# A change to a kernel

A Trainium2 kernel in Tile. Each change is traced through the code before it is run; then its result is given, and at the end why.

## The inputs

From the reference program:

~~~python
D_MODEL = 1024
BATCH = 1
SEQ = 512
DEPTH = 2
D_MIX = D_MODEL
D_SGU = D_MIX // 2
SGU_GROUPS = 4
SGU_GROUP_DIM = D_SGU // SGU_GROUPS
CHUNK = 128
D_ATTN = D_MIX - D_SGU
N_HEADS = 4
HEAD_DIM = D_ATTN // N_HEADS // 2
V_HEAD_DIM = 2 * HEAD_DIM
ROT_DIM = HEAD_DIM // 4
ROPE_THETA = 500000.0
Q_BLOCK = 128
D_FF = 2816
CONV_WIDTH = 3
EPS = 1e-6
D_IN = 2 * D_SGU + 3 * D_ATTN
kernel_name = "hybrid_sgu_diffattn_convffn"
_first_inputs = setup_inputs
_narrow_inputs = setup_inputs
~~~

The reference program's inputs, by name, type and shape:

~~~text
x: float32 [1, 512, 1024]
positions: int32 [1, 512]
attn_norm: float32 [2, 1024]
w_in: float32 [2, 1024, 2560]
sgu_v_norm: float32 [2, 512]
sgu_w_spatial: float32 [2, 4, 128, 128]
sgu_b_spatial: float32 [2, 4, 128]
lambda_q1: float32 [2, 64]
lambda_k1: float32 [2, 64]
lambda_q2: float32 [2, 64]
lambda_k2: float32 [2, 64]
subln_gain: float32 [2, 128]
w_out: float32 [2, 1024, 1024]
ffn_norm: float32 [2, 1024]
w_up: float32 [2, 1024, 5632]
conv_w: float32 [2, 3, 5632]
conv_b: float32 [2, 5632]
w_down: float32 [2, 2816, 1024]
final_norm: float32 [1024]
~~~

## The kernel

This version passes the check below. Parts that the changes do not touch are left out, as marked.

~~~python
import math
from collections import deque
from contextlib import ExitStack
from functools import partial
import numpy as np
import concourse.bass as bass
import concourse.tile as tile
from concourse import mybir
from concourse._compat import with_exitstack
from concourse.masks import make_identity
F32 = mybir.dt.float32
F32R = mybir.dt.float32r
BF16 = mybir.dt.bfloat16
I32 = mybir.dt.int32
AF = mybir.ActivationFunctionType
ALU = mybir.AluOpType
PSUM = bass.MemoryType.PSUM
P = 128
S = 512
D = 1024
KD = D // P
NT = S // P
DEPTH = 2
D_SGU = 512
NG = 4
NH = 4
HD = 64
ROT = 16
HALF = ROT // 2
D_FF = 2816
NF = D_FF // P
EPS = 1e-6
THETA = 500000.0
FF_SPLIT = (12, 10)
HEAD_LATE = 6
MIX_AT = (9, 10, 12, 13)
NEG = -1e30
C_AN = 0
C_FN = C_AN + DEPTH * KD
C_LN = C_FN + DEPTH * KD
C_CW = C_LN + KD
C_CB = C_CW + DEPTH * 2 * NF * 3
C_SL = C_CB + DEPTH * 2 * NF
C_VN = C_SL + DEPTH
N_PAR = C_VN + DEPTH * NG
def _pieces():
    out, rest = [], 2.0 * math.pi
    for _ in range(4):
        e = math.floor(math.log2(rest))
        q = 2.0 ** (e - 11)
        c = math.floor(rest / q) * q
        out.append(c)
        rest -= c
    return out
TWO_PI = _pieces()
MAGIC = 1.5 * 2.0**23
@with_exitstack
def trunk(ctx: ExitStack, tc, a, out):
    nc = tc.nc
    pool = lambda name, bufs, **kw: ctx.enter_context(tc.tile_pool(name=name, bufs=bufs, **kw))
    cp = pool("cp", 1)
    wp = pool("wp", 3)
# ... lines 63 to 67 left out
    ps_mm = pool("ps_mm", 4, space=PSUM)
    ps_sc = pool("ps_sc", 2, space=PSUM)
    ps_tr = pool("ps_tr", 2, space=PSUM)
    def slot(name):
        return sp.tile([P, S], F32R, tag="s", name=name)
    def fslot(name):
        return sp.tile([P, S], F32, tag="s", name=name)
    def tmp(name, n=S):
        return tp.tile([P, 514], F32, tag="t", name=name)[:, :n]
    def mm_bank(name):
        return ps_mm.tile([P, S], F32, tag="mm", name=name)
    def tr_bank(name):
        return ps_tr.tile([P, S], F32, tag="tr", name=name)
    pinned = [False]
    last = {}
    order = mybir.DependencyInfo(mybir.DependencyClass.NoSync, mybir.DependencyReason.DATA)
    def pin(i):
        if pinned[0]:
            i = i.ins
            if i.engine in last:
                tc.add_manual_dep(i, last[i.engine], order, reason="order")
            last[i.engine] = i.name
    class Ordered:
        def __init__(self, engine):
            self.engine = engine
        def __getattr__(self, op):
            return lambda *args, **kw: pin(getattr(self.engine, op)(*args, **kw))
    pe, act, dve, gps = Ordered(nc.tensor), Ordered(nc.scalar), Ordered(nc.vector), Ordered(nc.gpsimd)
    mm, transpose = pe.matmul, pe.transpose
    hT = [cp.tile([P, S], F32, tag=f"hT{m}", name=f"hT{m}") for m in range(KD)]
    par = cp.tile([P, N_PAR], F32, name="par")
    nc.scalar.dma_start(out=par[:, :C_CW], in_=a["par"][:, :C_CW])
    warm = cp.tile([P, 1], F32, name="warm")
    dve.memset(warm, 0.0)
    act.activation(warm, warm, AF.Sin)
    zeros = cp.tile([P, S], BF16, name="zeros")
    nc.vector.memset(zeros, 0.0)
    idle = mm_bank("idle")
    for i in range(9):
        mm(idle, zeros[:, :P], zeros, start=True, stop=True)
    specs = []
    for l in range(DEPTH):
        specs += [a["w_in"][l, c] for c in range(20)]
        specs += [a["w_out"][l, c] for c in range(8)]
        for half in range(2):
            lo = 0 if half == 0 else FF_SPLIT[0] // 2
            hi = lo + FF_SPLIT[half] // 2
            specs += [a["w_up"][l, c] for c in range(4 * lo, 4 * hi)]
            for c in range(4):
                w = a["w_dn%d" % half][l, c]
                specs += [w[:, k * 256 : min(k + 4, FF_SPLIT[half]) * 256] for k in range(0, FF_SPLIT[half], 4)]
    loaded = []
    AHEAD = 2
    def block(i):
        while len(loaded) <= min(i + AHEAD, len(specs) - 1):
            j = len(loaded)
            n = specs[j].shape[-1]
            if j >= len(specs) - 6:
                loaded.append(kept(j, n))
                continue
            raw = wp.tile([P, 1024], F32, tag="raw", name=f"raw{j}")[:, :n]
            h = wp.tile([P, 1024], F32R, tag="wh", name=f"wh{j}")[:, :n]
            lo = wp.tile([P, 1024], F32R, tag="wl", name=f"wl{j}")[:, :n]
            if j < KD // 4:
                for k in range(4):
                    m = 4 * j + k
                    c = slice(k * 256, (k + 1) * 256)
                    nc.sync.dma_start(out=hT[m], in_=a["xT"][m])
                    nc.sync.dma_start(out=raw[:, c], in_=specs[j][:, c])
                    if m < 2:
                        dve.tensor_copy(h[:, c], raw[:, c])
                    norm.scaled(m)
                    if m >= 2:
                        act.copy(h[:, c], raw[:, c])
                    dve.tensor_sub(lo[:, c], raw[:, c], h.bitcast(F32)[:, c])
                    if m < 4:
                        norm.squared(m, True)
            else:
                nc.sync.dma_start(out=raw, in_=specs[j])
                act.copy(h, raw)
                mixer = j % (len(specs) // DEPTH) < 28
                eng = gps if mixer and j > 1 or j % 3 == 1 else dve
                eng.tensor_sub(lo, raw, h.bitcast(F32))
            loaded.append((h, lo))
        return loaded[i]
    def kept(j, n):
        raw = wp.tile([P, 1024], F32, tag="raw", name=f"raw{j}")[:, :n]
        nc.sync.dma_start(out=raw, in_=specs[j])
        parts = []
        for o in range(0, n, S):
            h, lo = slot(f"wh{j}_{o}"), slot(f"wl{j}_{o}")
            r = raw[:, o : o + S]
            act.copy(h, r)
            (gps if (o // S + j) % 2 else dve).tensor_sub(lo, r, h.bitcast(F32))
            parts += [(h[:, c : c + 256], lo[:, c : c + 256]) for c in (0, 256)]
        return parts
    nxt = [0]
    def next_block():
        nxt[0] += 1
        return block(nxt[0] - 1)
    def feat_step(banks, x, w, col, first, last):
        (xh, xl), (h, lo) = x, w
        for j, b in enumerate(banks):
            c = slice(col + j * P, col + j * P + P)
            mm(b, h[:, c], xh, start=first, stop=False)
            mm(b, h[:, c], xl, start=False, stop=False)
            mm(b, lo[:, c], xh, start=False, stop=last)
    def feat_gemm(banks, xs):
        for k, x in enumerate(xs):
            if k % 4 == 0:
                w = next_block()
            feat_step(banks, x, w, k % 4 * 256, k == 0, k == len(xs) - 1)
            yield
    def tok_gemm(banks, xs):
        for k, (xh, xl) in enumerate(xs):
            if k % 4 == 0:
                h, lo = next_block()
            c = slice(k % 4 * 256, (k % 4 + 1) * 256)
            last = k == len(xs) - 1
            for t in range(NT):
                ts = slice(t * P, (t + 1) * P)
                o = banks[t // 2][:, t % 2 * 256 : t % 2 * 256 + 256]
                mm(o, xh[:, ts], h[:, c], start=k == 0 and t % 2 == 0, stop=False)
                mm(o, xh[:, ts], lo[:, c], start=False, stop=False)
                mm(o, xl[:, ts], h[:, c], start=False, stop=last and t % 2 == 1)
            yield
    def run(steps, n=None):
        for i, _ in enumerate(steps):
            if due:
                due.popleft()()
            if i + 1 == n:
                break
    due = deque()
    def nothing():
        pass
    def flush():
        while due:
            due.popleft()()
    ident = cp.tile([P, P], F32, name="ident")
    make_identity(nc, ident)
    mask = cp.tile([P, S], F32, name="mask")
    gps.memset(mask, 0.0)
    gps.affine_select(
        out=mask[:, S - P :], in_=mask[:, S - P :], compare_op=ALU.is_ge, fill=NEG,
        base=0, pattern=[[-1, P]], channel_multiplier=1,
    )
    CT = cp.tile([P, S], F32, name="CT")
    ST = cp.tile([P, S], F32, name="ST")
    wides = []
    def rotary_tables():
        W = NT * HALF
        posf = sm.tile([P, NT], F32, tag="posf", name="posf", bufs=1)
        v = nc.vector
        v.tensor_copy(posf, posi)
        T = lambda n: sm.tile([P, W], F32, tag=n, name=n, bufs=1)
        r = T("rr")
        v.tensor_tensor(
            out=r.rearrange("p (t f) -> p t f", f=HALF),
            in0=posf.unsqueeze(2).to_broadcast([P, NT, HALF]),
            in1=invf.unsqueeze(1).to_broadcast([P, NT, HALF]),
            op=ALU.mult,
        )
        def turns(name, unit):
            k = T(name)
            v.tensor_scalar(k, r, 1.0 / (2.0 * math.pi) / unit, MAGIC, op0=ALU.mult, op1=ALU.add)
            v.tensor_scalar(k, k, MAGIC, unit, op0=ALU.subtract, op1=ALU.mult)
            return k
        def less(k, c):
            v.scalar_tensor_tensor(r, k, -TWO_PI[c], r, op0=ALU.mult, op1=ALU.add)
        k1 = turns("k1", 2.0**24)
        less(k1, 0)
        less(k1, 1)
        k2 = turns("k2", 2.0**12)
        less(k2, 0)
        less(k1, 2)
        less(k2, 1)
        k3 = turns("k3", 1.0)
        less(k3, 0)
        less(k3, 1)
        less(k2, 2)
        less(k3, 2)
        less(k1, 3)
        less(k2, 3)
        k4 = turns("k4", 1.0)
        less(k4, 0)
        less(k4, 1)
        less(k4, 2)
        v.tensor_scalar(r, r, math.pi, -math.pi, op0=ALU.min, op1=ALU.max)
        cs = T("cs")
        v.tensor_scalar(cs, r, -1.0, None, op0=ALU.mult)
        v.tensor_tensor(out=cs, in0=cs, in1=r, op=ALU.max)
        v.tensor_scalar(cs, cs, -1.0, math.pi / 2, op0=ALU.mult, op1=ALU.add)
        sn = T("sn")
        nc.scalar.activation(sn, r, AF.Sin)
        nc.scalar.activation(cs, cs, AF.Sin)
        for nm, src, dst, fill in (("c", cs, CT, 1.0), ("s", sn, ST, 0.0)):
            wide = tp.tile([P, 514], F32, tag="t", name=f"wide{nm}")[:, :S]
            nc.gpsimd.memset(wide, fill)
            w5 = wide.rearrange("p (t c x f) -> p t c x f", t=NT, c=2, f=HALF)
            s3 = src.rearrange("p (t f) -> p t f", f=HALF)
            for c in range(2):
                if nm == "c":
                    v.tensor_copy(w5[:, :, c, 0, :], s3)
                else:
                    v.tensor_scalar(w5[:, :, c, 0, :], s3, -1.0, None, op0=ALU.mult)
                v.tensor_copy(w5[:, :, c, 1, :], s3)
            wides.append((nm, wide, dst))
    def rotary_turn():
        for nm, wide, dst in wides:
            bank = tr_bank(f"rot{nm}")
            for t in range(NT):
                transpose(bank[:, t * P : (t + 1) * P], wide[:, t * P : (t + 1) * P], ident)
            dve.tensor_copy(dst, bank)
    SHUF = [(i + HALF if i < HALF else i - HALF if i < ROT else i) for i in range(32)]
    def rsqrt(x, n, name):
        y = sm.tile([P, n], F32, tag=f"rs{n}", name=name, bufs=4)
        t = sm.tile([P, n], F32, tag=f"rt{n}", name=f"{name}t", bufs=2)
        v = nc.vector
        v.tensor_scalar(y.bitcast(I32), x.bitcast(I32), -0.5, 1597463007.0, op0=ALU.mult, op1=ALU.add)
        v.tensor_scalar(x, x, -0.5, None, op0=ALU.mult)
        for _ in range(3):
            v.tensor_mul(t, x, y)
            v.tensor_mul(t, t, y)
            v.scalar_tensor_tensor(y, t, 1.5, y, op0=ALU.add, op1=ALU.mult)
        return y
    class Norm:
        def __init__(self, tag, gcol):
            self.tag, self.gcol = tag, gcol
            self.acc = lp.tile([P, S], F32, tag="acc", name=f"acc_{tag}", bufs=1)
            self.parts = []
        def feed(self, m):
            self.scaled(m)
            self.squared(m)
        def scaled(self, m):
            g = par[:, self.gcol + m : self.gcol + m + 1]
            h = slot(f"gh{m}_{self.tag}")
            lo = slot(f"gl{m}_{self.tag}")
            act.activation(h, hT[m], AF.Identity, scale=g)
            dve.scalar_tensor_tensor(lo, hT[m], g, h.bitcast(F32), op0=ALU.mult, op1=ALU.subtract)
            self.parts.append((h, lo))
        def squared(self, m, on_pool=False):
            sq = self.acc if m == 0 else tmp(f"sq{m}_{self.tag}")
            if on_pool:
                gps.tensor_mul(sq, hT[m], hT[m])
            else:
                act.activation(sq, hT[m], AF.Square)
            if m > 0:
                (dve if m == KD - 1 or m > 4 and self.tag == "a0" else gps).tensor_add(self.acc, self.acc, sq)
        def sums(self):
            bank = tr_bank(f"ss_{self.tag}")
            for t in range(NT):
                transpose(bank[:, t * P : (t + 1) * P], self.acc[:, t * P : (t + 1) * P], ident)
            ss = sm.tile([P, NT], F32, tag="ss", name=f"ss_{self.tag}", bufs=2)
            dve.reduce_sum(ss, bank.rearrange("p (t d) -> p t d", t=NT), axis=mybir.AxisListType.X)
            nc.vector.tensor_scalar(ss, ss, 1.0 / D, EPS, op0=ALU.mult, op1=ALU.add)
            self.rcol = rsqrt(ss, NT, f"rcol_{self.tag}")
        def rows(self):
            rb = tr_bank(f"sr_{self.tag}")
            for t in range(NT):
                transpose(
                    rb[:, t * P : (t + 1) * P], self.rcol[:, t : t + 1].to_broadcast([P, P]), ident
                )
            self.rstd = lp.tile([P, S], F32, tag="rstd", name=f"rstd_{self.tag}")
            nc.scalar.copy(self.rstd, rb)
    def split(name, src, eng=None):
        h, lo = slot(f"{name}h"), slot(f"{name}l")
        act.copy(h, src)
        (eng or dve).tensor_sub(lo, src, h.bitcast(F32))
        return h, lo
    posi = sm.tile([P, NT], I32, tag="posi", name="posi", bufs=1)
    nc.scalar.dma_start(out=posi, in_=a["pos"])
    invf = sm.tile([P, HALF], F32, tag="invf", name="invf", bufs=1)
    nc.scalar.dma_start(out=invf, in_=a["invf"].partition_broadcast(P))
    norm = Norm("a0", C_AN)
    pinned[0] = True
    block(0)
    for m in range(4, KD):
        norm.squared(m)
    rotary_tables()
    nc.sync.dma_start(out=par[:, C_CW:], in_=a["par"][:, C_CW:])
    for l in range(DEPTH):
        lam_init = 0.8 - 0.6 * float(np.exp(-0.3 * l))
        xs = norm.parts
        lamv = tmp(f"lamv{l}", 4 * HD).rearrange("p (v d) -> p v d", d=HD)
        nc.sync.dma_start(out=lamv, in_=a["lam"][l].rearrange("(v d) -> v d", d=HD).partition_broadcast(P))
        bsb = lp.tile([P, NG, P], F32, tag="bsb", name=f"bsb{l}")
        nc.sync.dma_start(out=bsb, in_=a["b_s"][l].partition_broadcast(P))
        wsp = tmp(f"wsp{l}").rearrange("p (g q) -> p g q", g=NG)
        nc.sync.dma_start(out=wsp, in_=a["w_sT"][l])
        def small():
            lpr = sm.tile([P, 2, HD], F32, tag="lpr", name=f"lpr{l}", bufs=1)
            dve.tensor_mul(lpr, lamv[:, 0::2, :], lamv[:, 1::2, :])
            lsum = sm.tile([P, 2], F32, tag="lsum", name=f"lsum{l}", bufs=1)
            dve.reduce_sum(lsum, lpr, axis=mybir.AxisListType.X)
            act.activation(lsum, lsum, AF.Exp)
            nlam = sm.tile([P, 1], F32, tag="nlam", name=f"nlam{l}", bufs=2)
            dve.tensor_sub(nlam, lsum[:, 1:2], lsum[:, 0:1])
            dve.tensor_scalar(nlam, nlam, -lam_init, None, op0=ALU.add)
            sgain = sm.tile([P, 1], F32, tag="sgain", name=f"sgain{l}", bufs=2)
            dve.tensor_scalar(sgain, par[:, C_SL + l : C_SL + l + 1], 1.0 - lam_init, None, op0=ALU.mult)
            return nlam, sgain
        ws_h = lp.tile([P, NG, P], F32R, tag="wsh", name=f"wsh{l}")
        ws_l = lp.tile([P, NG, P], F32R, tag="wsl", name=f"wsl{l}")
        def spatial():
            gps.affine_select(
                out=wsp, in_=wsp, compare_op=ALU.is_ge, fill=0.0, base=0,
                pattern=[[0, NG], [1, P]], channel_multiplier=-1,
            )
            act.copy(ws_h, wsp)
            gps.tensor_sub(ws_l, wsp, ws_h.bitcast(F32))
        qs, ks = [None] * NH, [None] * NH
        va = [lp.tile([P, NH, 2, P], F32R, tag=f"va{t}", name=f"va{t}_{l}") for t in range(NT)]
        scale = HD**-0.5
        def rope(banks, store, at, name):
            t1, sh = [None, None], [None, None]
            def turn(j):
                sh[j] = tmp(f"{name}{l}_{at + j}sh")
                dve.stream_shuffle(sh[j], banks[j], SHUF)
                t1[j] = tmp(f"{name}{l}_{at + j}t1")
                dve.tensor_mul(t1[j], banks[j], Cr)
                gps.tensor_mul(sh[j], sh[j], Sr)
                gps.tensor_add(t1[j], t1[j], sh[j])
            def part(j):
                store[at + j] = split(f"{name}{l}_{at + j}", t1[j])
            due.extend([partial(turn, 0), partial(turn, 1), partial(part, 0), partial(part, 1)])
        def queries(hp):
            banks = [mm_bank(f"q{2 * hp + j}_{l}") for j in range(2)]
            yield from feat_gemm(banks, xs)
            rope(banks, qs, 2 * hp, "q")
        def keys(hp):
            banks = [mm_bank(f"k{2 * hp + j}_{l}") for j in range(2)]
            yield from feat_gemm(banks, xs)
            rope(banks, ks, 2 * hp, "k")
        def values(hp):
            banks = [mm_bank(f"va{b}_{hp}_{l}") for b in range(2)]
            yield from tok_gemm(banks, xs)
            def view(t):
                src = banks[t // 2][:, t % 2 * 256 : t % 2 * 256 + 256].rearrange("p (h d) -> p h d", h=2)
                return src, va[t][:, 2 * hp : 2 * hp + 2], norm.rcol[:, t : t + 1]
            def high(t):
                src, dst, r = view(t)
                act.activation(dst[:, :, 0], src, AF.Identity, scale=r)
            def low(t):
                src, dst, r = view(t)
                dve.scalar_tensor_tensor(
                    dst[:, :, 1], src, r, dst.bitcast(F32)[:, :, 0], op0=ALU.mult, op1=ALU.subtract
                )
            due.extend([
                lambda: (high(0), high(1)), lambda: (low(0), low(1), high(2), high(3)), lambda: (low(2), low(3)),
            ])
        vg, us, ya, ys = [None] * 2, [None] * NG, [None] * NH, [None] * NG
        def gate_values(gp):
            banks = [mm_bank(f"vs{b}_{gp}_{l}") for b in range(2)]
            yield from tok_gemm(banks, xs)
            gs = sm.tile([P, 8], F32, tag="gs", name=f"gs{l}_{gp}", bufs=2)
            vts, sqs = [None] * 2, [None] * 2
            r = []
            def gelu(b):
                vts[b] = tmp(f"vs{l}_{gp}_{b}")
                for x in range(2):
                    c = slice(x * 256, x * 256 + 256)
                    t = 2 * b + x
                    act.activation(vts[b][:, c], banks[b][:, c], AF.Gelu_apprx_tanh, scale=norm.rcol[:, t : t + 1])
            def square(b):
                sqs[b] = tmp(f"vq{l}_{gp}_{b}")
                act.activation(sqs[b], vts[b], AF.Square)
            def sums():
                for b in range(2):
                    dve.reduce_sum(
                        gs[:, 4 * b : 4 * b + 4], sqs[b].rearrange("p (x d) -> p x d", d=P), axis=mybir.AxisListType.X
                    )
                nc.vector.tensor_scalar(gs, gs, 1.0 / P, EPS, op0=ALU.mult, op1=ALU.add)
                r.append(rsqrt(gs, 8, f"gr{l}_{gp}"))
            def normed(b):
                v3 = vts[b].rearrange("p (x d) -> p x d", d=P)
                rb = r[0][:, 4 * b : 4 * b + 4].unsqueeze(2).to_broadcast([P, 4, P])
                dve.tensor_tensor(out=v3, in0=v3, in1=rb, op=ALU.mult)
            def parts():
                vg[gp] = [split(f"vg{l}_{gp}_{b}", vts[b]) for b in range(2)]
            due.extend([
                partial(gelu, 0), partial(gelu, 1), lambda: (square(0), square(1)), sums, nothing, nothing,
                lambda: (normed(0), normed(1)), parts,
            ])
        def gates(c):
            banks = [mm_bank(f"u{2 * c + j}_{l}") for j in range(2)]
            yield from feat_gemm(banks, xs)
            def one(j):
                us[2 * c + j] = fslot(f"u{2 * c + j}_{l}")
                dve.tensor_mul(us[2 * c + j], banks[j], norm.rstd)
            due.extend([partial(one, 0), partial(one, 1)])
        def gelu(g):
            act.activation(us[g], us[g], AF.Gelu_apprx_tanh)
# ... lines 460 to 469 left out
            def biased():
                ys[g] = fslot(f"y{l}_{g}")
                dve.scalar_tensor_tensor(
                    ys[g].rearrange("p (c q) -> p c q", c=NT),
                    bm.rearrange("p (c q) -> p c q", c=NT),
                    par[:, C_VN + l * NG + g : C_VN + l * NG + g + 1],
                    bsb[:, g, :].unsqueeze(1).to_broadcast([P, NT, P]),
                    op0=ALU.mult, op1=ALU.add,
                )
            return biased
        def gated(g):
            dve.tensor_mul(ys[g], ys[g], us[g])
            ys[g] = split(f"ys{l}_{g}", ys[g])
        class Head:
            def __init__(self, h):
                self.o = tmp(f"o{l}_{h}")
                self.esum = sm.tile([P, 2, NT], F32, tag="esum", name=f"esum{l}_{h}")
                self.ssq = sm.tile([P, NT], F32, tag="ssq", name=f"ssq{l}_{h}")
        class Unit:
            def __init__(self, h, qt, head):
                self.h, self.qt, self.n, self.head = h, qt, (qt + 1) * P, head
                self.name = f"{l}_{h}_{qt}"
            def scores(self):
                (qh, ql), (kh, kl) = qs[self.h], ks[self.h]
                n = self.n
                qsl = slice(n - P, n)
                bk = [ps_sc.tile([P, S], F32, tag="sc", name=f"sc{self.name}_{c}") for c in range(2)]
                for x, y, st, en in ((qh, kh, True, False), (qh, kl, False, False), (ql, kh, False, True)):
                    for c in range(2):
                        rows = slice(c * HD, (c + 1) * HD)
                        mm(bk[c][:, :n], x[rows, qsl], y[rows, :n], start=st, stop=en)
                self.mn = sm.tile([P, 2], F32, tag="mn", name=f"mn{self.name}")
                self.p = [tmp(f"s{self.name}_{c}") for c in range(2)]
                for c in range(2):
                    dve.tensor_tensor_reduce(
                        out=self.p[c][:, :n], in0=bk[c][:, :n], in1=mask[:, S - n :], op0=ALU.add, op1=ALU.min,
                        scale=-scale, scalar=3e38, accum_out=self.mn[:, c : c + 1],
                    )
            def exps(self):
                n, qt = self.n, self.qt
                for c in range(2):
                    p = self.p[c][:, :n]
                    act.activation(
                        p, p, AF.Exp, bias=self.mn[:, c : c + 1], scale=-1.0,
                        accum_out=self.head.esum[:, c, qt : qt + 1],
                    )
            def difference(self):
                n, qt = self.n, self.qt
                e0, e1 = [self.head.esum[:, c, qt : qt + 1] for c in range(2)]
                p0, p1 = [self.p[c][:, :n] for c in range(2)]
                cf = sm.tile([P, 2], F32, tag="cf", name=f"cf{self.name}")
                nc.vector.reciprocal(cf[:, 0:1], e1)
                nc.vector.scalar_tensor_tensor(cf[:, 1:2], e0, cf[:, 0:1], nlam, op0=ALU.mult, op1=ALU.mult)
                dve.scalar_tensor_tensor(p0, p1, cf[:, 1:2], p0, op0=ALU.mult, op1=ALU.add)
            def turn(self):
                self.bt = tr_bank(f"at{self.name}")
                for kt in range(self.qt + 1):
                    ksl = slice(kt * P, (kt + 1) * P)
                    transpose(self.bt[:, ksl], self.p[0][:, ksl], ident)
            def high(self):
                n = self.n
                self.a = [ap_.tile([P, S], F32R, tag=f"aT{x}", name=f"aT{x}{self.name}") for x in "hl"]
                act.copy(self.a[0][:, :n], self.bt[:, :n])
            def low(self):
                n = self.n
                ah, al = self.a
                dve.tensor_sub(al[:, :n], self.bt[:, :n], ah.bitcast(F32)[:, :n])
            def values(self):
                ah, al = self.a
                qt = self.qt
                self.bo = tr_bank(f"av{self.name}")
                for kt in range(qt + 1):
                    ksl = slice(kt * P, (kt + 1) * P)
                    v = va[kt][:, self.h]
                    mm(self.bo[:, : 2 * P], ah[:, ksl], v.rearrange("p x d -> p (x d)"), start=kt == 0, stop=False)
                    mm(self.bo[:, :P], al[:, ksl], v[:, 0], start=False, stop=kt == qt)
                self.o = self.head.o[:, qt * P : (qt + 1) * P]
            def out(self):
                dve.reduce_sum(self.o, self.bo[:, : 2 * P].rearrange("p (x d) -> p d x", x=2), axis=mybir.AxisListType.X)
            def out_square(self):
                sq = sm.tile([P, P], F32, tag="osq", name=f"osq{self.name}", bufs=2)
                act.activation(sq, self.o, AF.Square, accum_out=self.head.ssq[:, self.qt : self.qt + 1])
            def out_rms(self):
                v, ssq = nc.vector, self.head.ssq
                r0 = sm.tile([P, NT], F32, tag="r0", name=f"r0{self.name}")
                v.reciprocal(r0, self.head.esum[:, 0])
                v.tensor_mul(ssq, ssq, r0)
                v.tensor_mul(ssq, ssq, r0)
                v.tensor_scalar(ssq, ssq, 1.0 / P, EPS, op0=ALU.mult, op1=ALU.add)
                self.r = rsqrt(ssq, NT, f"or{self.name}")
                v.tensor_mul(self.r, self.r, r0)
            def out_norm(self):
                o3 = self.head.o.rearrange("p (t d) -> p t d", t=NT)
                dve.tensor_tensor(out=o3, in0=o3, in1=self.r.unsqueeze(2).to_broadcast([P, NT, P]), op=ALU.mult)
            def out_turn(self):
                self.bt = (mm_bank if self.h < 2 else tr_bank)(f"ot{self.name}")
                for t in range(NT):
                    transpose(self.bt[:, t * P : (t + 1) * P], self.head.o[:, t * P : (t + 1) * P], ident)
            def out_high(self):
                yh, yl = ya[self.h] = slot(f"yah{self.name}"), slot(f"yal{self.name}")
                act.activation(yh, self.bt, AF.Identity, scale=sgain)
            def out_low(self):
                yh, yl = ya[self.h]
                dve.scalar_tensor_tensor(yl, self.bt, sgain, yh.bitcast(F32), op0=ALU.mult, op1=ALU.subtract)
        def products():
            yield from gate_values(0)
            yield from queries(0)
            yield from gate_values(1)
            yield from keys(0)
            yield from values(0)
            yield from queries(1)
            yield from keys(1)
            yield from values(1)
            yield from gates(0)
            yield from gates(1)
            yield from project()
        pairs = []
        def project():
            pairs.extend([mm_bank(f"wo{2 * c + j}_{l}") for j in range(2)] for c in range(2))
            for k0 in range(0, KD, 2):
                w = next_block()
                for c in range(2):
                    for k in (k0, k0 + 1):
                        x = [ya[0], ya[1], ya[2], ys[0], ys[1], ys[2], ys[3], ya[3]][k]
                        feat_step(pairs[c], x, w, (2 * c + k - k0) * 256, k == 0, k == KD - 1)
                        yield
        pinned[0] = True
        last.clear()
        steps = products()
        run(steps, 8)
        due.extend([nothing, nothing])
        run(steps, 2)
        norm.sums()
        run(steps, 3)
        norm.rows()
        run(steps, 2)
        if l == 0:
            rotary_turn()
        Cr, Sr = fslot(f"Cr{l}"), fslot(f"Sr{l}")
        dve.tensor_mul(Cr, CT, norm.rstd)
        dve.tensor_mul(Sr, ST, norm.rstd)
        run(steps, 13)
        spatial()
        run(steps, 12)
        nlam, sgain = small()
        todo = [(h, qt) for h in range(NH) for qt in range(NT)]
        units = []
        biased = []
        def at(i):
            return units[i] if 0 <= i < len(units) else None
        for i in range(len(todo) + 2):
            u0 = None
            u1, u2, u3 = at(i - 1), at(i - 2), at(i - 3)
            ot = at(i - HEAD_LATE)
            if ot and ot.qt < NT - 1:
                ot = None
            if ot:
                ot.out_turn()
# ... lines 628 to 667 left out
            if i < 8:
                run(steps, 1)
            if i == len(todo):
                gated(0)
                gelu(2)
                gelu(3)
        end = units[-1]
        end.out()
        run(steps, 1)
        gated(1)
        end.out_square()
        end.out_rms()
        run(steps, 2)
        gated(2)
        run(steps, 2)
        end.out_norm()
        gated(3)
        run(steps, 1)
        end.out_turn()
        end.out_high()
        end.out_low()
        run(steps)
        flush()
        mixed = [ya[0], ya[1], ya[2], ys[0], ys[1], ys[2], ys[3], ya[3]]
        norm = Norm(f"f{l}", C_FN + l * KD)
        def residual(c, banks):
            for j in range(2):
                m = 2 * c + j
                dve.tensor_add(hT[m], banks[j], hT[m])
                norm.feed(m)
        for c in range(2):
            residual(c, pairs[c])
        for c in range(2, 4):
            banks = [mm_bank(f"wo{2 * c + j}_{l}") for j in range(2)]
            run(feat_gemm(banks, mixed))
            residual(c, banks)
        pinned[0] = False
        xs = norm.parts
        def conv(bank, f, name):
            u = tmp(f"up_{name}", S + 2)
            gps.memset(u[:, 0:2], 0.0)
            dve.tensor_mul(u[:, 2:], bank, norm.rstd)
            w = lambda j: par[:, C_CW + (l * 2 * NF + f) * 3 + j :][:, 0:1]
            b = par[:, C_CB + l * 2 * NF + f :][:, 0:1]
            c = tmp(name)
            act.activation(c, u[:, 0:S], AF.Identity, scale=w(0), bias=b)
            for j in (1, 2):
                dve.scalar_tensor_tensor(c, u[:, j : j + S], w(j), c, op0=ALU.mult, op1=ALU.add)
            return c
        f0 = 0
        last_layer = l == DEPTH - 1
        for half in range(2):
            nf = FF_SPLIT[half]
# ... lines 721 to 757 left out
    H = S // 2
    gain = [par[:, C_LN + m : C_LN + m + 1] for m in range(KD)]
    acc = lp.tile([P, S], F32, tag="acc", name="acc_last")
    def squares(m, cs, n):
        x = hT[m][:, cs]
        sq = acc if m == 0 else tmp(f"sq{m}_{cs.start}", n)
        if n < S and m == KD - 1:
            dve.tensor_mul(sq, x, x)
        else:
            act.activation(sq, x, AF.Square)
        if m > 0:
            (dve if m > 5 else gps).tensor_add(acc[:, cs], acc[:, cs], sq)
        act.activation(x, x, AF.Identity, scale=gain[m])
    for m in range(4):
        squares(m, slice(0, S), S)
    def products(th, c, js, amid=None):
        cs = slice(th * H, th * H + H)
        bank = mm_bank(f"dl{th}_{c}_{js[0]}")
        outs = {j: bank[:, i * H : (i + 1) * H] for i, j in enumerate(js)}
        for k, (xh, xl) in enumerate(acts):
            if amid and k == 2:
                amid()
            xh, xl = xh[:, cs], xl[:, cs]
            last_k = k == len(acts) - 1
            for j in js:
                h, lo = [w[:, j * P : (j + 1) * P] for w in weights[c][k]]
                mm(outs[j], h, xh, start=k == 0 and j == js[0], stop=False)
                mm(outs[j], h, xl, start=False, stop=False)
                mm(outs[j], lo, xh, start=False, stop=last_k and j == js[-1])
        for j in js:
            m = 2 * c + j
            dve.tensor_add(hT[m][:, cs], outs[j], hT[m][:, cs])
            squares(m, cs, H)
    def columns(th):
        bank = tr_bank(f"ss_last{th}")
# ... lines 793 to 795 left out
        ss = sm.tile([P, 2], F32, tag="ss2", name=f"ss_last{th}", bufs=2)
        t = sm.tile([P, 2], F32, tag="st2", name=f"st_last{th}", bufs=2)
        r = sm.tile([P, 2], F32, tag="sr2", name=f"rcol_last{th}", bufs=2)
# ... lines 799 to 801 left out
        xm = sm.tile([P, 2], F32, tag="sm2", name=f"sm_last{th}", bufs=2)
# ... lines 803 to 808 left out
    def result(th, r):
        cs = slice(th * H, th * H + H)
        bank, other = tr_bank(f"sr_last{th}"), mm_bank(f"sc_last{th}")
# ... lines 812 to 814 left out
        rstd = lp.tile([P, H], F32, tag="rstd", name=f"rstd_last{th}")
# ... lines 816 to 837 left out
    result(1, columns(1))
def _block(w, c0, n, k0, nk):
    b = w[k0 * P : (k0 + nk) * P, c0 : c0 + n].reshape(nk, P, n)
    return b.transpose(1, 0, 2).reshape(P, nk * n)
def _feat(w, c0):
    return [_block(w, c0, 256, k, 4) for k in range(0, KD, 4)]
def _cols(v):
    return v.reshape(v.shape[0] // P, P, *v.shape[1:]).swapaxes(0, 1)
# ... lines 846 to 852 left out
        win.append([b for c in (o_v, o_q, o_v + 256, o_k, o_a, o_q + 256, o_k + 256, o_a + 256, 0, 256) for b in _feat(w, c)])
        wo = w_out[l].reshape(KD, P, D)[[4, 5, 6, 0, 1, 2, 3, 7]].reshape(D, D)
        part = lambda c, k, n: _block(wo, 256 * c, 256, k, n)
        both = lambda k: np.concatenate([part(0, k, 2), part(1, k, 2)], axis=1)
        wout.append([both(k) for k in (0, 2, 4, 6)] + [b for c in (2, 3) for b in _feat(wo, 256 * c)])
        wup.append([b for c in range(NF // 2) for o in (0, D_FF) for b in _feat(w_up[l], o + 256 * c)])
        wd0.append([_block(w_dn[l], 256 * c, 256, 0, n0) for c in range(4)])
        wd1.append([_block(w_dn[l], 256 * c, 256, n0, n1) for c in range(4)])
    par = np.concatenate(
        [_cols(i["attn_norm"][l]) for l in range(DEPTH)]
        + [_cols(i["ffn_norm"][l]) for l in range(DEPTH)]
        + [_cols(i["final_norm"])]
        + [_cols(np.ascontiguousarray(i["conv_w"][l].T)).reshape(P, -1) for l in range(DEPTH)]
        + [_cols(i["conv_b"][l]) for l in range(DEPTH)]
# ... lines 867 to 870 left out
    lam = np.stack([i["lambda_q1"], i["lambda_k1"], i["lambda_q2"], i["lambda_k2"]], axis=1)
# ... lines 872 to 883 left out
def kernel(**inputs):
# ... lines 885 to 888 left out
    for name, v in _layout({k: np.asarray(v) for k, v in inputs.items()}).items():
        v = np.ascontiguousarray(v)
        arrays[f"in_{name}"] = v
        aps[name] = nc.dram_tensor(f"in_{name}", v.shape, mybir.dt.from_np(v.dtype), kind="ExternalInput").ap()
    out = nc.dram_tensor("out_0", (KD, P, S), F32, kind="ExternalOutput").ap()
# ... lines 894 to 899 left out
~~~

## The check

Each version is built for the chip and then run in the instruction-level simulator with its race detector on. The run must end, and the outputs must be finite and agree with the reference within bounds. A version can fail by a data race, a semaphore race, a deadlock, NaN or inf, wrong values, a read of memory that it has not written, or a refusal by the build. The simulator fills memory that was never written with NaN and refuses most reads of bytes that still belong to an earlier tile. Tile gives a tile its slot at its first write; tiles of one tag take their slots in the order in which the code first writes them, while other ready work may be reordered; a deadlock over slots is found when the kernel is built.

## Change 1, to the kernel above

~~~diff
--- before.py
+++ after.py
@@ -76,6 +76,8 @@
         return tp.tile([P, 514], F32, tag="t", name=name)[:, :n]
     def mm_bank(name):
         return ps_mm.tile([P, S], F32, tag="mm", name=name)
+    def sc_bank(name):
+        return ps_sc.tile([P, S], F32, tag="sc", name=name)
     def tr_bank(name):
         return ps_tr.tile([P, S], F32, tag="tr", name=name)
     pinned = [False]
@@ -93,6 +95,7 @@
         def __getattr__(self, op):
             return lambda *args, **kw: pin(getattr(self.engine, op)(*args, **kw))
     pe, act, dve, gps = Ordered(nc.tensor), Ordered(nc.scalar), Ordered(nc.vector), Ordered(nc.gpsimd)
+    sync = Ordered(nc.sync)
     mm, transpose = pe.matmul, pe.transpose
     hT = [cp.tile([P, S], F32, tag=f"hT{m}", name=f"hT{m}") for m in range(KD)]
     par = cp.tile([P, N_PAR], F32, name="par")
@@ -117,9 +120,9 @@
                 w = a["w_dn%d" % half][l, c]
                 specs += [w[:, k * 256 : min(k + 4, FF_SPLIT[half]) * 256] for k in range(0, FF_SPLIT[half], 4)]
     loaded = []
-    AHEAD = 2
+    AHEAD = [2]
     def block(i):
-        while len(loaded) <= min(i + AHEAD, len(specs) - 1):
+        while len(loaded) <= min(i + AHEAD[0], len(specs) - 1):
             j = len(loaded)
             n = specs[j].shape[-1]
             if j >= len(specs) - 6:
@@ -128,28 +131,45 @@
             raw = wp.tile([P, 1024], F32, tag="raw", name=f"raw{j}")[:, :n]
             h = wp.tile([P, 1024], F32R, tag="wh", name=f"wh{j}")[:, :n]
             lo = wp.tile([P, 1024], F32R, tag="wl", name=f"wl{j}")[:, :n]
-            if j < KD // 4:
-                for k in range(4):
-                    m = 4 * j + k
-                    c = slice(k * 256, (k + 1) * 256)
-                    nc.sync.dma_start(out=hT[m], in_=a["xT"][m])
-                    nc.sync.dma_start(out=raw[:, c], in_=specs[j][:, c])
-                    if m < 2:
-                        dve.tensor_copy(h[:, c], raw[:, c])
-                    norm.scaled(m)
-                    if m >= 2:
-                        act.copy(h[:, c], raw[:, c])
-                    dve.tensor_sub(lo[:, c], raw[:, c], h.bitcast(F32)[:, c])
-                    if m < 4:
-                        norm.squared(m, True)
-            else:
-                nc.sync.dma_start(out=raw, in_=specs[j])
-                act.copy(h, raw)
-                mixer = j % (len(specs) // DEPTH) < 28
-                eng = gps if mixer and j > 1 or j % 3 == 1 else dve
-                eng.tensor_sub(lo, raw, h.bitcast(F32))
+            (sync if j < 6 else nc.sync).dma_start(out=raw, in_=specs[j])
+            act.copy(h, raw)
+            mixer = j % (len(specs) // DEPTH) < 28
+            eng = gps if (j > 6 if mixer else j % 3 == 1) else dve
+            eng.tensor_sub(lo, raw, h.bitcast(F32))
             loaded.append((h, lo))
         return loaded[i]
+    def opening():
+        first = [[], []]
+        for m in range(KD):
+            sync.dma_start(out=hT[m], in_=a["xT"][m])
+            c = slice(m % 2 * 256, m % 2 * 256 + 256)
+            if m % 2 == 0:
+                tiles = [(fslot(f"or{b}_{m}"), slot(f"oh{b}_{m}"), slot(f"ol{b}_{m}")) for b in range(2)]
+            for b, (r, h, lo) in enumerate(tiles):
+                spec = specs[2 * b + m // 4]
+                sync.dma_start(out=r[:, c], in_=spec[:, m % 4 * 256 : (m % 4 + 1) * 256])
+                first[b].append((h[:, c], lo[:, c]))
+            if m == 0:
+                r, h, lo = tiles[0]
+                dve.tensor_copy(h[:, c], r[:, c])
+                dve.tensor_sub(lo[:, c], r[:, c], h.bitcast(F32)[:, c])
+            norm.scaled(m)
+            for b, (r, h, lo) in enumerate(tiles):
+                if m > 0 or b > 0:
+                    act.copy(h[:, c], r[:, c])
+                    dve.tensor_sub(lo[:, c], r[:, c], h.bitcast(F32)[:, c])
+            norm.squared(m)
+            if m > 0:
+                for _ in range(2):
+                    next(rotary)
+            if m == 5:
+                loaded.extend([None] * 4)
+                AHEAD[0] = 0
+                block(4)
+        block(5)
+        AHEAD[0] = 2
+        nxt[0] = 4
+        return first
     def kept(j, n):
         raw = wp.tile([P, 1024], F32, tag="raw", name=f"raw{j}")[:, :n]
         nc.sync.dma_start(out=raw, in_=specs[j])
@@ -178,18 +198,20 @@
                 w = next_block()
             feat_step(banks, x, w, k % 4 * 256, k == 0, k == len(xs) - 1)
             yield
+    def tok_step(banks, x, w, first, last):
+        (xh, xl), (h, lo) = x, w
+        for t in range(NT):
+            ts = slice(t * P, (t + 1) * P)
+            o = banks[t // 2][:, t % 2 * 256 : t % 2 * 256 + 256]
+            mm(o, xh[:, ts], h, start=first and t % 2 == 0, stop=False)
+            mm(o, xh[:, ts], lo, start=False, stop=False)
+            mm(o, xl[:, ts], h, start=False, stop=last and t % 2 == 1)
     def tok_gemm(banks, xs):
-        for k, (xh, xl) in enumerate(xs):
+        for k, x in enumerate(xs):
             if k % 4 == 0:
                 h, lo = next_block()
             c = slice(k % 4 * 256, (k % 4 + 1) * 256)
-            last = k == len(xs) - 1
-            for t in range(NT):
-                ts = slice(t * P, (t + 1) * P)
-                o = banks[t // 2][:, t % 2 * 256 : t % 2 * 256 + 256]
-                mm(o, xh[:, ts], h[:, c], start=k == 0 and t % 2 == 0, stop=False)
-                mm(o, xh[:, ts], lo[:, c], start=False, stop=False)
-                mm(o, xl[:, ts], h[:, c], start=False, stop=last and t % 2 == 1)
+            tok_step(banks, x, (h[:, c], lo[:, c]), k == 0, k == len(xs) - 1)
             yield
     def run(steps, n=None):
         for i, _ in enumerate(steps):
@@ -217,8 +239,9 @@
     def rotary_tables():
         W = NT * HALF
         posf = sm.tile([P, NT], F32, tag="posf", name="posf", bufs=1)
-        v = nc.vector
+        v = dve
         v.tensor_copy(posf, posi)
+        yield
         T = lambda n: sm.tile([P, W], F32, tag=n, name=n, bufs=1)
         r = T("rr")
         v.tensor_tensor(
@@ -227,42 +250,46 @@
             in1=invf.unsqueeze(1).to_broadcast([P, NT, HALF]),
             op=ALU.mult,
         )
+        yield
         def turns(name, unit):
             k = T(name)
             v.tensor_scalar(k, r, 1.0 / (2.0 * math.pi) / unit, MAGIC, op0=ALU.mult, op1=ALU.add)
+            yield
             v.tensor_scalar(k, k, MAGIC, unit, op0=ALU.subtract, op1=ALU.mult)
+            yield
             return k
         def less(k, c):
             v.scalar_tensor_tensor(r, k, -TWO_PI[c], r, op0=ALU.mult, op1=ALU.add)
-        k1 = turns("k1", 2.0**24)
-        less(k1, 0)
-        less(k1, 1)
-        k2 = turns("k2", 2.0**12)
-        less(k2, 0)
-        less(k1, 2)
-        less(k2, 1)
-        k3 = turns("k3", 1.0)
-        less(k3, 0)
-        less(k3, 1)
-        less(k2, 2)
-        less(k3, 2)
-        less(k1, 3)
-        less(k2, 3)
-        k4 = turns("k4", 1.0)
-        less(k4, 0)
-        less(k4, 1)
-        less(k4, 2)
+            yield
+        k1 = yield from turns("k1", 2.0**24)
+        yield from less(k1, 0)
+        yield from less(k1, 1)
+        k2 = yield from turns("k2", 2.0**12)
+        yield from less(k2, 0)
+        yield from less(k1, 2)
+        yield from less(k2, 1)
+        k3 = yield from turns("k3", 1.0)
+        yield from less(k3, 0)
+        yield from less(k3, 1)
+        yield from less(k2, 2)
+        yield from less(k3, 2)
+        yield from less(k1, 3)
+        yield from less(k2, 3)
+        k4 = yield from turns("k4", 1.0)
+        yield from less(k4, 0)
+        yield from less(k4, 1)
+        yield from less(k4, 2)
         v.tensor_scalar(r, r, math.pi, -math.pi, op0=ALU.min, op1=ALU.max)
         cs = T("cs")
         v.tensor_scalar(cs, r, -1.0, None, op0=ALU.mult)
         v.tensor_tensor(out=cs, in0=cs, in1=r, op=ALU.max)
         v.tensor_scalar(cs, cs, -1.0, math.pi / 2, op0=ALU.mult, op1=ALU.add)
         sn = T("sn")
-        nc.scalar.activation(sn, r, AF.Sin)
-        nc.scalar.activation(cs, cs, AF.Sin)
+        act.activation(sn, r, AF.Sin)
+        act.activation(cs, cs, AF.Sin)
         for nm, src, dst, fill in (("c", cs, CT, 1.0), ("s", sn, ST, 0.0)):
             wide = tp.tile([P, 514], F32, tag="t", name=f"wide{nm}")[:, :S]
-            nc.gpsimd.memset(wide, fill)
+            gps.memset(wide, fill)
             w5 = wide.rearrange("p (t c x f) -> p t c x f", t=NT, c=2, f=HALF)
             s3 = src.rearrange("p (t f) -> p t f", f=HALF)
             for c in range(2):
@@ -305,14 +332,11 @@
             act.activation(h, hT[m], AF.Identity, scale=g)
             dve.scalar_tensor_tensor(lo, hT[m], g, h.bitcast(F32), op0=ALU.mult, op1=ALU.subtract)
             self.parts.append((h, lo))
-        def squared(self, m, on_pool=False):
+        def squared(self, m):
             sq = self.acc if m == 0 else tmp(f"sq{m}_{self.tag}")
-            if on_pool:
-                gps.tensor_mul(sq, hT[m], hT[m])
-            else:
-                act.activation(sq, hT[m], AF.Square)
+            act.activation(sq, hT[m], AF.Square)
             if m > 0:
-                (dve if m == KD - 1 or m > 4 and self.tag == "a0" else gps).tensor_add(self.acc, self.acc, sq)
+                (dve if m == KD - 1 or self.tag == "a0" else gps).tensor_add(self.acc, self.acc, sq)
         def sums(self):
             bank = tr_bank(f"ss_{self.tag}")
             for t in range(NT):
@@ -340,20 +364,18 @@
     nc.scalar.dma_start(out=invf, in_=a["invf"].partition_broadcast(P))
     norm = Norm("a0", C_AN)
     pinned[0] = True
-    block(0)
-    for m in range(4, KD):
-        norm.squared(m)
-    rotary_tables()
-    nc.sync.dma_start(out=par[:, C_CW:], in_=a["par"][:, C_CW:])
+    rotary = rotary_tables()
+    first = opening()
+    sync.dma_start(out=par[:, C_CW:], in_=a["par"][:, C_CW:])
     for l in range(DEPTH):
         lam_init = 0.8 - 0.6 * float(np.exp(-0.3 * l))
         xs = norm.parts
         lamv = tmp(f"lamv{l}", 4 * HD).rearrange("p (v d) -> p v d", d=HD)
-        nc.sync.dma_start(out=lamv, in_=a["lam"][l].rearrange("(v d) -> v d", d=HD).partition_broadcast(P))
+        sync.dma_start(out=lamv, in_=a["lam"][l].rearrange("(v d) -> v d", d=HD).partition_broadcast(P))
         bsb = lp.tile([P, NG, P], F32, tag="bsb", name=f"bsb{l}")
-        nc.sync.dma_start(out=bsb, in_=a["b_s"][l].partition_broadcast(P))
+        sync.dma_start(out=bsb, in_=a["b_s"][l].partition_broadcast(P))
         wsp = tmp(f"wsp{l}").rearrange("p (g q) -> p g q", g=NG)
-        nc.sync.dma_start(out=wsp, in_=a["w_sT"][l])
+        sync.dma_start(out=wsp, in_=a["w_sT"][l])
         def small():
             lpr = sm.tile([P, 2, HD], F32, tag="lpr", name=f"lpr{l}", bufs=1)
             dve.tensor_mul(lpr, lamv[:, 0::2, :], lamv[:, 1::2, :])
@@ -390,8 +412,10 @@
             def part(j):
                 store[at + j] = split(f"{name}{l}_{at + j}", t1[j])
             due.extend([partial(turn, 0), partial(turn, 1), partial(part, 0), partial(part, 1)])
+        def query_banks(hp):
+            return [mm_bank(f"q{2 * hp + j}_{l}") for j in range(2)]
         def queries(hp):
-            banks = [mm_bank(f"q{2 * hp + j}_{l}") for j in range(2)]
+            banks = query_banks(hp)
             yield from feat_gemm(banks, xs)
             rope(banks, qs, 2 * hp, "q")
         def keys(hp):
@@ -416,9 +440,8 @@
                 lambda: (high(0), high(1)), lambda: (low(0), low(1), high(2), high(3)), lambda: (low(2), low(3)),
             ])
         vg, us, ya, ys = [None] * 2, [None] * NG, [None] * NH, [None] * NG
-        def gate_values(gp):
-            banks = [mm_bank(f"vs{b}_{gp}_{l}") for b in range(2)]
-            yield from tok_gemm(banks, xs)
+        def gate_values(gp, banks, steps):
+            yield from steps
             gs = sm.tile([P, 8], F32, tag="gs", name=f"gs{l}_{gp}", bufs=2)
             vts, sqs = [None] * 2, [None] * 2
             r = []
@@ -493,7 +516,7 @@
                 (qh, ql), (kh, kl) = qs[self.h], ks[self.h]
                 n = self.n
                 qsl = slice(n - P, n)
-                bk = [ps_sc.tile([P, S], F32, tag="sc", name=f"sc{self.name}_{c}") for c in range(2)]
+                bk = [sc_bank(f"sc{self.name}_{c}") for c in range(2)]
                 for x, y, st, en in ((qh, kh, True, False), (qh, kl, False, False), (ql, kh, False, True)):
                     for c in range(2):
                         rows = slice(c * HD, (c + 1) * HD)
@@ -571,10 +594,28 @@
             def out_low(self):
                 yh, yl = ya[self.h]
                 dve.scalar_tensor_tensor(yl, self.bt, sgain, yh.bitcast(F32), op0=ALU.mult, op1=ALU.subtract)
+        def value_banks(gp, bank=mm_bank):
+            return [bank(f"vs{b}_{gp}_{l}") for b in range(2)]
+        def both_first():
+            vb, qb = value_banks(0), query_banks(0)
+            def steps():
+                for k, x in enumerate(xs):
+                    tok_step(vb, x, first[0][k], k == 0, k == KD - 1)
+                    yield
+                    feat_step(qb, x, first[1][k], 0, k == 0, k == KD - 1)
+                    yield
+            yield from gate_values(0, vb, steps())
+            rope(qb, qs, 0, "q")
         def products():
-            yield from gate_values(0)
-            yield from queries(0)
-            yield from gate_values(1)
+            if l == 0:
+                yield from both_first()
+                banks = value_banks(1, sc_bank)
+            else:
+                banks = value_banks(0)
+                yield from gate_values(0, banks, tok_gemm(banks, xs))
+                yield from queries(0)
+                banks = value_banks(1)
+            yield from gate_values(1, banks, tok_gemm(banks, xs))
             yield from keys(0)
             yield from values(0)
             yield from queries(1)
@@ -583,34 +624,48 @@
             yield from gates(0)
             yield from gates(1)
             yield from project()
-        pairs = []
+        pairs, final = [], []
         def project():
             pairs.extend([mm_bank(f"wo{2 * c + j}_{l}") for j in range(2)] for c in range(2))
-            for k0 in range(0, KD, 2):
+            for k0 in range(0, KD - 2, 2):
                 w = next_block()
                 for c in range(2):
                     for k in (k0, k0 + 1):
-                        x = [ya[0], ya[1], ya[2], ys[0], ys[1], ys[2], ys[3], ya[3]][k]
-                        feat_step(pairs[c], x, w, (2 * c + k - k0) * 256, k == 0, k == KD - 1)
+                        x = [ya[0], ya[1], ya[2], ys[0], ys[1], ys[2]][k]
+                        feat_step(pairs[c], x, w, (2 * c + k - k0) * 256, k == 0, False)
                         yield
+            final.append(next_block())
+        def project_last(k):
+            for c in range(2):
+                feat_step(pairs[c], mixed[k], final[0], (2 * c + k - KD + 2) * 256, False, k == KD - 1)
         pinned[0] = True
         last.clear()
         steps = products()
-        run(steps, 8)
-        due.extend([nothing, nothing])
-        run(steps, 2)
-        norm.sums()
-        run(steps, 3)
-        norm.rows()
-        run(steps, 2)
         if l == 0:
+            run(steps, 16)
+            due.extend([nothing] * 4)
+            norm.sums()
+            for _ in rotary:
+                pass
+            run(steps, 4)
+            norm.rows()
+            run(steps, 2)
             rotary_turn()
+        else:
+            run(steps, 8)
+            due.extend([nothing, nothing])
+            run(steps, 2)
+            norm.sums()
+            run(steps, 3)
+            norm.rows()
+            run(steps, 2)
         Cr, Sr = fslot(f"Cr{l}"), fslot(f"Sr{l}")
         dve.tensor_mul(Cr, CT, norm.rstd)
         dve.tensor_mul(Sr, ST, norm.rstd)
-        run(steps, 13)
+        run(steps, 28 - (22 if l == 0 else 15))
         spatial()
         run(steps, 12)
+        flush()
         nlam, sgain = small()
         todo = [(h, qt) for h in range(NH) for qt in range(NT)]
         units = []
@@ -682,13 +737,21 @@
         run(steps, 2)
         end.out_norm()
         gated(3)
-        run(steps, 1)
+        run(steps)
+        mixed = [ya[0], ya[1], ya[2], ys[0], ys[1], ys[2], ys[3], None]
+        late = [sc_bank(f"wo{4 + j}_{l}") for j in range(2)]
+        more = feat_gemm(late, mixed)
+        AHEAD[0] = 1
+        run(more, 6)
+        AHEAD[0] = 2
         end.out_turn()
         end.out_high()
         end.out_low()
-        run(steps)
+        mixed[-1] = ya[3]
+        project_last(KD - 2)
+        run(more, 1)
+        project_last(KD - 1)
         flush()
-        mixed = [ya[0], ya[1], ya[2], ys[0], ys[1], ys[2], ys[3], ya[3]]
         norm = Norm(f"f{l}", C_FN + l * KD)
         def residual(c, banks):
             for j in range(2):
@@ -697,10 +760,11 @@
                 norm.feed(m)
         for c in range(2):
             residual(c, pairs[c])
-        for c in range(2, 4):
-            banks = [mm_bank(f"wo{2 * c + j}_{l}") for j in range(2)]
-            run(feat_gemm(banks, mixed))
-            residual(c, banks)
+        run(more)
+        residual(2, late)
+        banks = [mm_bank(f"wo{6 + j}_{l}") for j in range(2)]
+        run(feat_gemm(banks, mixed))
+        residual(3, banks)
         pinned[0] = False
         xs = norm.parts
         def conv(bank, f, name):
~~~

### Trace

1. Hunks in order.
 - `sc_bank`: helper over `ps_sc` (tag "sc", 2 banks).
 - `sync = Ordered(nc.sync)`: pinned SP DMAs.
 - `AHEAD` becomes a list; `block` loses its special path for j < 2; the `eng` choice changes.
 - `opening()`: loads hT and blocks 0 to 3 into "s" slots, blocks 4 and 5 into `wp`.
 - `tok_step` is factored out of `tok_gemm`.
 - `rotary_tables` becomes a generator on pinned engines.
 - `squared` loses `on_pool`; the a0 adds go to DVE.
 - `both_first`, `value_banks`, `query_banks`: layer 0 interleaves gate values 0 and queries 0; gate values 1 use sc banks.
 - `project` stops at k = 5 and keeps a fourth block in `final`; `project_last` does k = 6, 7; `late` runs in sc banks with `AHEAD` 1.
 - Step counts change and a `flush()` is added.

2. Weight mapping in `opening`: `spec = specs[2 * b + m // 4]`. The layout line orders `w_in` as `o_v, o_q, o_v + 256, o_k, ...`, two blocks each. So b=0 gets blocks 0 and 1 (gate values 0), b=1 gets 2 and 3 (queries 0). The column `m % 4 * 256` is K-tile m within its block. m=0: spec 0, columns 0:256, slot half 0. m=5: spec 1 or 3, columns 256:512, half 1. m=7: columns 768:1024, half 1. `first[b]` has eight pairs of 256 columns, and `feat_step(..., 0, ...)` slices 0:128 and 128:256. Indices agree.

3. Are all halves written before being read? For m=0, b=0, DVE writes h and lo; the guard `if m > 0 or b > 0` covers every other pair with `act.copy` and `dve.tensor_sub`. Each half's DMA precedes it in code, so Tile orders the access. Every half that a matmul reads has a writer.

4. Slots of "s" in the opening: 16 for gh/gl, 16 for oh/ol, at most 8 raw, so 40. The pool's size is left out. The passing kernel holds xs, q/k parts and vg parts at the same time. Raw slots are also freed once their two halves are converted, which depends on no later DMA. No cycle appears here.

5. `wp` after the opening: `loaded.extend([None] * 4)`, `AHEAD[0] = 0`, `block(4)`: the loop runs while len ≤ 4, so it loads j=4 only. `block(5)` loads 5. Then `nxt[0] = 4` and AHEAD 2. The None entries are never fetched: the first `next_block` asks for 4 and loads 6. Three slots hold 4, 5, 6. Block 7 is loaded on asking for 5, after all matmuls of block 4 have been written.

6. Rotary generator: yields are 1 (posf), 1 (r), 8 in four `turns`, and `less` calls 2+3+6+3 = 14, so 24. `opening` calls `next` twice for m = 1..7, which is 14; no StopIteration. `for _ in rotary` finishes it, filling `wides` before `rotary_turn`. `return k` through `yield from` gives the k tiles. The operations are unchanged; posi and invf DMAs precede the first `next`.

7. Queue `due` in layer 0. `run(steps, 16)` covers both_first's 16 yields with `due` empty. Four `nothing` are added, then `norm.sums()` defines rcol. Step 17 resumes both_first: gate values 0 append 8 items, rope appends 4. Pops: 17–20 nothing, 21–22 gelu (rcol exists), then `rotary_turn`, Cr and Sr. `28 - 22 = 6` makes 28 steps, the same total as 8+2+3+2+13. Pops 23–28: squares, sums, two nothing, normed. 29: parts? Recount follows.

8. The 12 items after the four nothings are gelu, gelu, squares, sums, nothing, nothing, normed, parts, turn, turn, part, part, at steps 21 to 32. So normed is at 27, parts at 28 and turns at 29 and 30, after Cr and Sr. Gate values 1 are appended at step 25 and pop at 33–40; the keys' rope is appended at 33 and is still queued at step 40. Is `ks[0]` None when scores begin? The added `flush()` after `run(steps, 12)` runs those four items. This closes it. In layer 1 the keys' rope pops at 33–36, so the flush is empty.

9. PSUM in layer 0. mm has 4 banks: `idle` (written only, by earlier PE work), vs0 pair, q pair. The fourth writes after idle's release, in PE order. Keys write at step 25; the vs0 banks were read by gelu at 21–22. Values write at 33; the q banks were read at 29–30. Gate values 1 use the two sc banks, read by gelu at 33–34, before any score. Each bank opens with `start` at t%2==0 of k=0; its other half finds cleared bits and overwrites, which the Trainium skill's PSUM page gives for a group sharing a bank in disjoint columns. Interleaving tok and feat steps touches different banks.

10. Tag "t" in layer 0: lamv, wsp, both wides, two vts, then two squares after the wides are transposed. The passing order kept the wides alive from before the layer with lamv, wsp and vts too. Pinned SP order puts lamv and wsp after block 5; their slots depend on squares whose hT DMAs come earlier on SP. No cycle.

11. Projection weights; let W0..W7 be the `w_out` blocks. Asking W0, W1, W2 loads to W4. `final.append(next_block())` asks W3 and loads W5, so slots hold W3, W4, W5. With `AHEAD[0] = 1`, `late` asks W4 at k=0 (W5 already loaded) and W5 at k=4, which loads W6. W6's `act.copy` is pinned on ACT before `out_high`, while W3 is read by `project_last(7)`, which needs `out_high`. Would W6 wait for W3?

12. Allocation takes slots from the free pool, and W4's last reads are late steps k=0..3, on PE ahead of `out_turn` and free of ya[3]. W6 can take W4's slot; live are W3, W5, W6, exactly three. With AHEAD 2, W7 would have needed W3 and closed a cycle; AHEAD 1 avoids that. The later `next_block` for W6 (AHEAD 2) loads W7 and W8 after W3 and W5 are finished.

13. `mixed` has None at index 7. `run(more, 6)` reaches k=5; `break` leaves `more` alive, since the name still holds it. `mixed[-1] = ya[3]` follows `out_high` and `out_low`; the list iterator sees it at k=7. `project_last(6)`: columns (2c)·256; `project_last(7)`: (2c+1)·256, which matches `both(k)`: two K-tiles for c=0, then two for c=1. `stop` falls at k=7.

14. `project` now yields 12, and `run(steps)` after `gated(3)` finishes them. The x list needs ys up to 2, split by `gated(2)`. The late sc banks follow the last scores. The last head's turn uses tr (h=3), not a mm bank held by pairs. The final mm pair writes after residuals 0 and 1 read theirs. Partly left-out unit-loop lines cannot be checked, but they are unchanged.

15. Engines: ACT, DVE and gps operands are SBUF or, for the PSUM reads, ACT or DVE. `on_pool` has no printed caller left. The riskiest access is W6's write while W3 is held; it closes by `AHEAD[0] = 1` with W4 released at late k=3. A pass is forecast, with residual doubt about hidden pool sizes and unit-loop lines.

Verdict before the run: it passes the check (chance of passing: 80 in 100).

### Result

The version passed the check. It also gave the right result on a Trainium2 chip.

## Why change 1 passed

A near version deadlocked:

~~~text
DeadlockException: Deadlock detected!
Tile wh27_2263 (needed by I-2266, InstTensorCopy from kernel.py::96) is waiting for a slot of tag 'wh' of pool 'wp' (bufs=3); all of that tag's slots are held by wh23_2128, wh25_2225, wh26_2233.
Tile raw30_2454 (needed by I-2457, InstDMACopy from kernel.py::134) is waiting for a slot of tag 'raw' of pool 'wp' (bufs=3); all of that tag's slots are held by raw27_2262, raw28_2374, raw29_2404.
If the tiles on a line above must be live at the same time, raise bufs= for their tag or give some of them another tag.
  line 954, in kernel: with tile.TileContext(nc) as tc:
~~~

From that version to this one:

~~~diff
--- before.py
+++ after.py
@@ -121,7 +121,7 @@
                 specs += [w[:, k * 256 : min(k + 4, FF_SPLIT[half]) * 256] for k in range(0, FF_SPLIT[half], 4)]
     loaded = []
-    AHEAD = 2
-    def block(i, ahead=AHEAD):
-        while len(loaded) <= min(i + ahead, len(specs) - 1):
+    AHEAD = [2]
+    def block(i):
+        while len(loaded) <= min(i + AHEAD[0], len(specs) - 1):
             j = len(loaded)
             n = specs[j].shape[-1]
@@ -165,6 +165,8 @@
             if m == 5:
                 loaded.extend([None] * 4)
-                block(4, 0)
-        block(5, 0)
+                AHEAD[0] = 0
+                block(4)
+        block(5)
+        AHEAD[0] = 2
         nxt[0] = 4
         return first
@@ -740,5 +742,7 @@
         late = [sc_bank(f"wo{4 + j}_{l}") for j in range(2)]
         more = feat_gemm(late, mixed)
+        AHEAD[0] = 1
         run(more, 6)
+        AHEAD[0] = 2
         end.out_turn()
         end.out_high()
~~~

The riskiest place is the stretch of `late` before `end.out_turn()`. `w_out` starts at spec 20, so `final` holds block 23 until `project_last(KD - 1)`, whose second operand is `ya[3]`, made by `end.out_high()` and `end.out_low()`. Inside `run(more, 6)`, k = 4 asks for block 25, which `late` also needs at k = 7, again after `ya[3]`.

In this version `AHEAD[0] = 1` makes that request load only 26. It takes the slot of 24, last read at k = 3 by matmuls ahead of `out_turn`. Slots 23, 25, 26 are then full, and nothing more is asked for until 23 and 25 are spent.

The near version kept an ahead of 2 there, so block 27 was also loaded. Its message says so: `wh27_2263` waits while `wh23_2128`, `wh25_2225`, `wh26_2233` hold all three slots. Its `act.copy(h, raw)` is pinned on ACT ahead of `out_high`, so the holders cannot finish; that link is read from the code; of the pinning the message shows only `kernel.py::96`, the `return lambda` line of `Ordered`. `raw30_2454` waiting behind `raw27_2262` follows likewise.

The rule, three slots per tag in `wp` and a build-time deadlock, comes from the code and message.

The trace in hindsight. Steps 11 and 12 decided it, naming blocks 3, 5, 6 as the three live slots and block 7 as the one an ahead of 2 would add; the message shows wh23, wh25, wh26 and wh27. Step 12's "W7 would have needed W3" is incomplete: block 25 was held as well, by `late` at k = 7.
Step 7's "Pops 23–28: squares, sums, two nothing, normed" lists five items for six pops; `parts` is at 28, as step 8 corrects.
These counts hold: 24 rotary yields, 40 steps before the flush, 12 projection yields.
Steps 4 and 10 rested on pool sizes left out, and step 14 on the left-out unit loop; the simulator pass settles those for the build and run.

To carry over. When a change keeps a weight block alive until a late operand exists, count the slots of its tag, including every block the prefetch loads on the same pinned engine before that operand is produced.
